# A change to a kernel

A Trainium2 kernel in Tile for eight cores. Each change is traced through the code before it is run; then its result is given, and at the end why.

## The inputs

From the reference program:

~~~python
D_MODEL = 1024
BATCH = 1
SEQ = 256
DEPTH = 2
CHUNK = 64
Q_BLOCK = 128
D_FF = 2816
NORM_EPS = 1e-6
A_HEADS = 4
A_QK_DIM = 64
A_V_DIM = 2 * A_QK_DIM
A_WIDTH = A_HEADS * A_V_DIM
A_COLS = 3 * A_WIDTH
B_HEAD_DIM = 64
B_WIDTH = D_MODEL - A_WIDTH
B_HEADS = B_WIDTH // B_HEAD_DIM
B_DECAY_RANK = 64
B_A_RANK = 64
B_GATE_RANK = 128
B_VRES_RANK = 32
B_LN_EPS = 64e-5
B_COLS = 3 * B_WIDTH + B_DECAY_RANK + B_A_RANK + B_GATE_RANK
B_SPLITS = [B_WIDTH, 2 * B_WIDTH, 3 * B_WIDTH, 3 * B_WIDTH + B_DECAY_RANK,
            3 * B_WIDTH + B_DECAY_RANK + B_A_RANK]
EVEN_IN = A_COLS + B_COLS
C_HEADS = 4
C_QK_DIM = D_MODEL // C_HEADS
C_V_DIM = 2 * C_QK_DIM
C_QK_WIDTH = C_HEADS * C_QK_DIM
C_V_WIDTH = C_HEADS * C_V_DIM
ODD_IN = 2 * C_QK_WIDTH + 2 * C_V_WIDTH
N_EVEN = (DEPTH + 1) // 2
N_ODD = DEPTH // 2
kernel_name = 'hybrid_diffattn_rwkv7_retention_macaron'
~~~

The reference program's inputs, by name, type and shape, before any split over the cores:

~~~text
x: bfloat16 [1, 256, 1024]
norms: bfloat16 [2, 6, 1024]
ffn_wgu: bfloat16 [2, 2, 1024, 5632]
ffn_wd: bfloat16 [2, 2, 2816, 1024]
even_w_in: bfloat16 [1, 1024, 3328]
even_w_out: bfloat16 [1, 1024, 1024]
diff_lam: bfloat16 [1, 4, 64]
diff_subln: bfloat16 [1, 128]
rwkv_mu: bfloat16 [1, 1792]
rwkv_vec: bfloat16 [1, 7, 512]
rwkv_w_up: bfloat16 [1, 64, 512]
rwkv_a_up: bfloat16 [1, 64, 512]
rwkv_g_up: bfloat16 [1, 128, 512]
rwkv_v0: bfloat16 [0, 512]
rwkv_v_down: bfloat16 [0, 512, 32]
rwkv_v_up: bfloat16 [0, 32, 512]
odd_w_in: bfloat16 [1, 1024, 6144]
odd_w_out: bfloat16 [1, 2048, 1024]
~~~

## The kernel

This version passes the check below. Parts that the changes do not touch are left out, as marked.

~~~python
import math
import numpy as np
import ml_dtypes
import concourse.bass as bass
import concourse.tile as tile
from concourse import mybir
BF = mybir.dt.bfloat16
F32 = mybir.dt.float32
I32 = mybir.dt.int32
A = mybir.AluOpType
AF = mybir.ActivationFunctionType
NR = 8
SEQ = 256
D = 1024
T = 128
KT = 8
# ... lines 17 to 19 left out
def input_shard_spec():
    ax = ("core_a", "core_b", "hbm")
    return {
        "ffn_wd": (None, None, ax, None),
        "odd_w_out": (None, ax, None),
        "rwkv_w_up": (None, None, ax),
        "rwkv_a_up": (None, None, ax),
        "rwkv_g_up": (None, None, ax),
        "rwkv_vec": (None, None, ax),
    }
def _shared_consts():
# ... lines 31 to 44 stand in the diff
    i = np.arange(SEQ, dtype=np.float64)
    dist = np.abs(i[:, None] - i[None, :])
    allowed = (i[None, :] // 64) <= (i[:, None] // 64)
    for c in range(NR):
# ... lines 49 to 54 left out
        dm = np.where(allowed, np.exp(math.log(g) * dist), 0.0) / 16.0
# ... lines 56 to 60 left out
class Conductor:
    def __init__(self, filler):
        self.streams, self.events, self.pe, self.filler = [], {}, 0.0, filler
    def add(self, gen, ready):
        self.streams.append([gen, ready, None])
    def run(self):
        self.streams += self.events.pop("stopped", [])
        while self.streams:
# ... lines 69 to 87 left out
            elif r[0] == "wait":
# ... lines 89 to 98 left out
class K:
    def __init__(self, tc, ins, outs):
        self.tc, self.nc, self.ins, self.outs = tc, tc.nc, ins, outs
    def wt(self, H, shape, dt, tag, bufs=1):
        return self.work.tile(shape, dt, tag=f"{tag}{H}", name=f"{tag}{H}", bufs=bufs)
    def pmm(self, H, dt=F32):
        return self.ps.tile([128, 512 if dt is F32 else 1024], dt, tag=f"mm{H}", name=f"mm{H}", bufs=2)
    def pst(self, H, dt=F32):
        return self.ps.tile([128, 512 if dt is F32 else 1024], dt, tag=f"st{H}", name=f"st{H}", bufs=1)
    def pat(self, H, dt=F32):
        return self.ps.tile([128, 512 if dt is F32 else 1024], dt, tag="at", name="at", bufs=1)
    def rsq(self, H, src, parts, n, scale, eps, tag):
        nc = self.nc
        ln = self.wt(H, [128, n], F32, tag + "l")[0:parts, :]
        out = self.wt(H, [128, n], F32, tag + "o")[0:parts, :]
        if eps is None:
            nc.scalar.activation(ln, src, AF.Ln, scale=scale)
        else:
            nc.scalar.activation(ln, src, AF.Ln, scale=scale, bias=eps[0:parts, :])
        nc.scalar.activation(out, ln, AF.Exp, scale=-0.5)
        return out
    def sigm(self, out, src, tmp, nbias=None, scale=-1.0):
        nc = self.nc
        if nbias is None:
            nc.scalar.activation(tmp, src, AF.Exp, scale=scale)
        else:
            nc.scalar.activation(tmp, src, AF.Exp, scale=scale, bias=nbias)
        n = tmp.shape[0]
        nc.scalar.activation(tmp, tmp, AF.Ln, bias=self.one1[0:n, :])
        nc.scalar.activation(out, tmp, AF.Exp, scale=-1.0)
    def wdma(self, out, in_):
        i = self.nc.sync.dma_start(out=out, in_=in_)
        if self.paced is not None:
            if len(self.paced) >= 3:
                self.tc.add_manual_dep(
                    i.ins, self.paced[-3].ins.name,
                    mybir.DependencyInfo(mybir.DependencyClass.Sync, mybir.DependencyReason.DATA),
                    reason="pace weight loads")
            self.paced.append(i)
    def load_all(self):
        nc, ins, W, C = self.nc, self.ins, self.wp, self.cp
# ... lines 140 to 146 stand in the diff
        nc.scalar.dma_start(out=sc[:, 0:512], in_=shared[:, 0:512])
        nc.scalar.dma_start(out=nrow[:], in_=ins["norms"].rearrange("l i (k p) -> (l i k) p", p=128))
        nc.scalar.dma_start(out=xa[1][:], in_=ins["x"][0, 128:256, :])
        pid = nc.sync.partition_id()
        h = pid // 2
        m = pid % 2
        self.wgu, self.wd = {}, {}
        self.paced = None
        def ffn_gu(l, i, split):
            wg = W.tile([128, KT, 2 * FF], BF, tag="wgu", name=f"wgu{l}{i}", bufs=2)
# ... lines 157 to 171 left out
        for H in range(2):
            self.wdma(out=xo[16 * H:16 * H + 16, :], in_=ins["x"][0, bass.ds(pid * 16 + 128 * H, 16), :])
        ffn_d(0, 0)
        prow = C.tile([32, 128], BF, name="prow")
# ... lines 176 to 194 stand in the diff
        self.wdma(out=pc[:], in_=percore[bass.ds(pid, 1), :, :].rearrange("o p c -> p (o c)"))
        self.biasA, self.biasB = pc[:, 0:128], pc[:, 128:384]
        self.dmask = [pc[:, 384:512], pc[:, 512:640]]
        lamr = C.tile([1, 256], BF, name="lamr")
# ... lines 199 to 217 stand in the diff
            s = src[0, :, 3072:3328] if off is None else src[0, :, bass.ds(off, n)]
            self.wdma(out=we[:, :, dst:dst + n], in_=s.rearrange("(k p) c -> p k c", p=128))
        self.we = we
        woe = W.tile([128, D], BF, name="woe")
        self.wdma(out=woe[0:64, :], in_=ins["even_w_out"][0, bass.ds(pid * 64, 64), :])
        self.wdma(out=woe[64:128, :], in_=ins["even_w_out"][0, bass.ds(512 + pid * 64, 64), :])
# ... lines 224 to 229 left out
        self.wdma(out=woo[:], in_=ins["odd_w_out"][0].rearrange("(j p) c -> p j c", p=128))
# ... lines 231 to 239 left out
    def prep_small(self):
        nc, C, W = self.nc, self.cp, self.work
# ... lines 242 to 248 left out
    def prep_x(self):
        nc, C = self.nc, self.cp
# ... lines 251 to 254 left out
        for H in range(2):
# ... lines 256 to 259 left out
            nc.scalar.activation(x2[:], x[:], AF.Square)
            self.x2.append(x2)
    def prep_even(self):
        nc, C, W = self.nc, self.cp, self.work
        pt = self.pat(1, BF)
# ... lines 265 to 282 stand in the diff
        nc.vector.tensor_mul(lp[:, 0, :], lr[:, 0, :], lr[:, 1, :])
        nc.vector.tensor_mul(lp[:, 1, :], lr[:, 2, :], lr[:, 3, :])
        ls = C.tile([1, 2], F32, name="ls")
        nc.vector.reduce_sum(ls[:], lp[:], axis=mybir.AxisListType.X)
        nc.scalar.activation(ls[:], ls[:], AF.Exp)
        lam = C.tile([1, 1], F32, name="lam")
        nc.vector.scalar_tensor_tensor(lam[:], ls[:, 1:2], -1.0, ls[:, 0:1], A.mult, A.add)
        nc.vector.tensor_scalar(lam[:], lam[:], -1.0, -0.2, A.mult, A.add)
        onef = C.tile([1, 128], F32, name="onef")
        nc.vector.memset(onef[:], 1.0)
        pl = self.pat(1)
        nc.tensor.matmul(pl[:, 0:1], lhsT=onef[:], rhs=lam[:], start=True, stop=True)
# ... lines 295 to 301 stand in the diff
        x = self.xin[H]
        sq = self.work.tile([128, D], BF, tag="junk", name="fsq")
        ss = self.wt(H, [128, 1], F32, "fss")
        nc.scalar.activation(sq[:], x[:], AF.Square, accum_out=ss[:])
        rs = self.rsq(H, ss[:], 128, 1, 1.0 / D, self.eps6, "fr")
# ... lines 307 to 322 left out
    def mmk(self, out, w, c0, n, h):
        for k in range(KT):
            self.nc.tensor.matmul(out, lhsT=w[:, k, c0:c0 + n], rhs=h(k), start=(k == 0), stop=(k == KT - 1))
    def out_proj(self, H, lhs_list, rhs_list, extra=None):
# ... lines 327 to 329 left out
        for hb in range(2):
            ps = self.pmm(H)
# ... lines 332 to 347 left out
    def exchange_rs(self, key, part, n=128):
        cc = self.cc
        land = self.lands[key]
        lv = land[:].rearrange("p (r f) -> p r f", r=NR)
        sem = self.sems.pop(0)
        inc = cc.remote_dma_broadcast_einops(lv, part[:], remote_sem=sem, rearrange="R p S f -> S p R f")
        cc.wait_inc(sem, inc, acquire=[land[:]])
        return lv
    def exchange_ag(self, key, src, n):
        cc = self.cc
        land = self.lands[key]
        lv = land[:].rearrange("p (r f) -> p r f", r=NR)
        sem = self.sems.pop(0)
        inc = cc.remote_dma_broadcast_einops(lv, src, remote_sem=sem, repeat="R p f -> S p R f")
        cc.wait_inc(sem, inc, acquire=[land[:]])
        return lv
    def reduce_norm(self, H, lv, gi, gnext, key, scale=None):
# ... lines 365 to 372 left out
        S = self.wt(H, [128, KT, 48], BF, "S48")
# ... lines 374 to 384 left out
        ps = self.pat(H)
# ... lines 386 to 390 left out
        rs = self.rsq(H, ps[:, 0:16], 128, 16, 1.0 / D, self.eps6, "r1")
# ... lines 392 to 405 left out
        xg = self.wt(H, [128, KT, 16], F32, "xg")
        gb2 = self.g[:, gnext[0], gnext[1], :].unsqueeze(2).to_broadcast([128, KT, 16])
        nc.vector.tensor_tensor(xg[:], x[:], gb2, A.mult)
        hs = self.wt(H, [128, KT, 16], BF, "hs")
        nc.vector.tensor_tensor(hs[:], xg[:], rs2.unsqueeze(1).to_broadcast([128, KT, 16]), A.mult)
# ... lines 411 to 417 stand in the diff
        yield (300, 2300 + 1700)
        return lambda k: hv[:, :, k, :]
    def ffn(self, l, i, h, H):
# ... lines 421 to 441 left out
        part = yield from self.out_proj(H, [wd[0:sz, j, :] for j, sz in enumerate(FSZ)],
                                        [act[0:sz, j, :] for j, sz in enumerate(FSZ)])
# ... lines 444 to 469 stand in the diff
        pscs = self.pat(H)
        for mp in range(2):
            psc = pscs[:, mp * 256:mp * 256 + 256]
            for kb in range(nk):
                nc.tensor.matmul(psc[:, kb * 128:(kb + 1) * 128], lhsT=qk[64 * mp:64 * mp + 64, 0, :],
                                 rhs=self.kT[kb][64 * mp:64 * mp + 64, :], start=True, stop=True)
            s = self.wt(H, [128, 256], F32, "s")[:, 0:nk * 128]
            nc.vector.scalar_tensor_tensor(s, psc[:, 0:nk * 128], 0.125, bias, A.mult, A.add)
# ... lines 478 to 484 stand in the diff
            rc = self.wt(H, [128, 1], F32, f"rc{mp}")
# ... lines 486 to 495 stand in the diff
        for kb in range(nk):
            nc.tensor.transpose(ptp[:, kb * 128:(kb + 1) * 128], p[:, kb * 128:(kb + 1) * 128], self.ident[:])
        pT = self.wt(H, [128, 256], BF, "pT")[:, 0:nk * 128]
        nc.scalar.copy(pT, ptp[:, 0:nk * 128])
        yield (64 * nk, 600)
# ... lines 501 to 504 left out
        sq = self.wt(H, [128, 128], BF, "asq")
# ... lines 506 to 509 left out
        rs = self.rsq(H, ss[:], 128, 1, 1.0 / 128, self.eps6, "ar")
        dg = self.wt(H, [128, 128], BF, "dg")
        nc.vector.tensor_scalar(dg[:], self.ident[:], rs, None, A.mult)
        yield (64 * nk, 2000)
        pr = self.pat(H)
        nc.tensor.matmul(pr[0:64, 0:128], lhsT=oa[:], rhs=dg[:], start=True, stop=True)
# ... lines 516 to 750 stand in the diff
        qk = E.tile([128, 4, T], BF, name=f"oqk{H}")
        ps = self.pmm(H)
        for c in range(4):
            self.mmk(ps[:, c * 128:(c + 1) * 128], wo, c * 128, 128, h)
# ... lines 755 to 769 left out
        sg = self.wt(H, [128, 256], F32, "e0")
        self.sigm(sg[:], psg[:, 0:256], sg[:])
        nc.vector.tensor_tensor(sg[:], sg[:], psg[:, 0:256], A.mult)
        nk = H + 1
        if H == 1:
            yield ("wait", "oqk0")
# ... lines 776 to 785 left out
        py = self.pmm(H)
# ... lines 787 to 790 left out
        sq = self.wt(H, [128, 2, T], BF, "pT")
        nc.scalar.activation(sq[:].rearrange("p a t -> p (a t)"), py[:, 0:256], AF.Square)
        yield (128 * nk, 500)
        pq = self.pst(H)
# ... lines 795 to 801 left out
        lv = self.exchange_rs(("r", 1, 1, H), part, 144)
        yield (512, 2500)
        return lv
    def odd_scale(self, H):
        def go(lv):
# ... lines 807 to 815 left out
            rs = self.rsq(H, sp[:].rearrange("p h t -> p (h t)"), 128, 64, 1.0 / 512, self.eps6, "or")
# ... lines 817 to 829 left out
    def finish(self, H):
        nc, W = self.nc, self.work
# ... lines 832 to 839 left out
        lv = self.exchange_ag(("a", 1, 2, H), o[:], 128)
        dst = self.outs[0][0, H * 128:(H + 1) * 128, :].rearrange("(r t) (k d) -> (t k) r d", t=16, k=KT)
        (nc.sync if H == 0 else nc.scalar).dma_start(out=dst, in_=lv)
    def run(self):
        from contextlib import ExitStack
        tc, nc = self.tc, self.nc
        with ExitStack() as st:
# ... lines 847 to 855 left out
            for l in range(2):
                for s in range(3):
                    for H in range(2):
                        n = NR * (144 if (l == 1 and s == 1) else 128)
                        self.lands["r", l, s, H] = self.lp.tile([128, n], BF, name=f"lr{l}{s}{H}")
                    for H in range(2):
# ... lines 862 to 867 stand in the diff
                self.sems = list(cc.sems)
                cst = self.cp.tile([128, 3], F32, name="cst")
                for i, val in enumerate((1.0, 1e-6, 64e-5)):
                    nc.vector.memset(cst[:, i:i + 1], val)
                self.one1, self.eps6, self.eps5 = (cst[:, i:i + 1] for i in range(3))
# ... lines 873 to 875 left out
                self.mixT = [self.ep.tile([128, T], BF, name=f"mix{H}") for H in range(2)]
                cond = Conductor(self.keep_warm)
                self.dummy = self.ps.tile([128, 512], F32, tag="dm", name="dm", bufs=1)
                cond.add(self.main(0), 4500)
                cond.add(self.main(1), 7000)
                with tc.manual_schedule(engines=MANUAL):
                    cond.run()
                cond.filler = lambda gap: None
                cond.run()
                cond.filler = self.keep_warm
# ... lines 886 to 895 stand in the diff
        return lv
    def keep_warm(self, gap):
        for _ in range(int(gap * FILL / 230)):
            self.nc.tensor.matmul(self.dummy[:], lhsT=self.ident, rhs=self.sc[:, 0:512], start=True, stop=True)
    def main(self, H):
        h = yield from self.first_h(H)
        for l in range(2):
# ... lines 903 to 912 stand in the diff
            else:
                lv = yield from self.odd(H, h)
            h = yield from self.reduce_norm(H, lv, (l, 3), (l, 4), (l, 1), self.odd_scale(H) if l else None)
            lv = yield from self.ffn(l, 1, h, H)
            h = yield from self.reduce_norm(H, lv, (l, 5), (1, 0) if l == 0 else None, (l, 2))
# ... lines 918 to 920 left out
~~~

## The check

Each version is built for the chip and then run in the instruction-level simulator with its race detector on. The run must end, and the outputs must be finite and agree with the reference within bounds. A version can fail by a data race, a semaphore race, a deadlock, NaN or inf, wrong values, a read of memory that it has not written, or a refusal by the build. The simulator fills memory that was never written with NaN and refuses most reads of bytes that still belong to an earlier tile. Tile gives a tile its slot at its first write; tiles of one tag take their slots in the order in which the code first writes them, while other ready work may be reordered; a deadlock over slots is found when the kernel is built.

## Change 1, to the kernel above

~~~diff
--- before.py
+++ after.py
@@ -31,14 +31,14 @@
     p = np.arange(128)
     ident = np.eye(128, dtype=np.float32)
     ones = np.ones((128, 128), np.float32)
-    cent = np.zeros((128, 64), np.float32)
-    cent[:64] = np.eye(64) - 1.0 / 64
+    blk64 = (p[:, None] // 64 == p[None, :] // 64).astype(np.float32)
+    cent = ident - blk64 / 64
     strict_u = (p[:, None] < p[None, :]).astype(np.float32)
     incl_u = (p[:, None] <= p[None, :]).astype(np.float32)
     strict_l = strict_u.T
     blk16 = (p[:, None] // 16 == p[None, :] // 16).astype(np.float32)
     parts = [ident, ones, cent, strict_u, incl_u, strict_l, strict_u * blk16, strict_l * blk16]
-    parts.append(strict_l * (1 - blk16))
+    parts += [strict_l * (1 - blk16), blk64]
     return np.concatenate(parts, axis=1).astype(ml_dtypes.bfloat16)
 def _core_consts():
     out = np.zeros((NR, 128, 640), np.float32)
@@ -140,7 +140,7 @@
         shared = nc.inline_tensor(_shared_consts(), name="shared_consts")
         percore = nc.inline_tensor(_core_consts(), name="core_consts")
         xa = [self.work.tile([128, D], BF, tag="big", name=f"xin{H}", bufs=4) for H in range(2)]
-        sc = C.tile([128, 1088], BF, name="sc")
+        sc = C.tile([128, 1280], BF, name="sc")
         nrow = C.tile([96, 128], BF, name="nrow")
         xo = C.tile([32, D], BF, name="xo")
         nc.sync.dma_start(out=xa[0][:], in_=ins["x"][0, 0:128, :])
@@ -176,19 +176,18 @@
         nc.gpsimd.memset(prow[:], 0.0)
         mu = ins["rwkv_mu"]
         q = nc.sync
-        self.wdma(out=prow[0:1, 0:64], in_=mu[0:1, bass.ds(pid * 64, 64)])
-        self.wdma(out=prow[0:1, 64:128], in_=mu[0:1, bass.ds(512 + pid * 64, 64)])
-        self.wdma(out=prow[1:2, 0:64], in_=mu[0:1, bass.ds(1024 + pid * 64, 64)])
-        self.wdma(out=prow[1:2, 64:128], in_=mu[0:1, 1536:1600])
-        self.wdma(out=prow[2:3, 0:64], in_=mu[0:1, 1600:1664])
-        self.wdma(out=prow[3:4, :], in_=mu[0:1, 1664:1792])
-        self.wdma(out=prow[4:11, 0:64], in_=ins["rwkv_vec"][0, :, :])
-        self.wdma(out=prow[11:12, 0:64], in_=ins["diff_subln"][0:1, bass.ds(m * 64, 64)])
-        wup = C.tile([128, 64], BF, name="wup")
-        aup = C.tile([64, 64], BF, name="aup")
+        two = lambda ap, n: ap.unsqueeze(1).to_broadcast([n, 2, 64])
+        for i in range(3):
+            self.wdma(out=prow[i:i + 1, :].rearrange("o (a c) -> o a c", a=2),
+                      in_=two(mu[0:1, bass.ds(512 * i + pid * 64, 64)], 1))
+        self.wdma(out=prow[3:5, :], in_=mu[0:1, 1536:1792].rearrange("o (a c) -> (o a) c", a=2))
+        self.wdma(out=prow[5:12, :].rearrange("o (a c) -> o a c", a=2), in_=two(ins["rwkv_vec"][0, :, :], 7))
+        self.wdma(out=prow[12:13, 0:64], in_=ins["diff_subln"][0:1, bass.ds(m * 64, 64)])
+        wup = C.tile([64, 64], BF, name="wup")
+        aup = C.tile([128, 64], BF, name="aup")
         gup = C.tile([128, 64], BF, name="gup")
-        self.wdma(out=wup[64:128, :], in_=ins["rwkv_w_up"][0])
-        self.wdma(out=aup[:], in_=ins["rwkv_a_up"][0])
+        self.wdma(out=wup[:], in_=ins["rwkv_w_up"][0])
+        self.wdma(out=aup[64:128, :], in_=ins["rwkv_a_up"][0])
         self.wdma(out=gup[:], in_=ins["rwkv_g_up"][0])
         self.wup, self.aup, self.gup = wup, aup, gup
         pc = C.tile([128, 640], F32, name="pc")
@@ -199,19 +198,18 @@
         self.wdma(out=lamr[:], in_=ins["diff_lam"][0].rearrange("(o a) b -> o (a b)", o=1))
         self.nrow, self.prow, self.lamr = nrow, prow, lamr
         self.paced = []
-        self.wdma(out=sc[:, 512:1088], in_=shared[:, 512:1088])
+        self.wdma(out=sc[:, 512:1280], in_=shared[:, 512:1280])
         self.xin, self.xo, self.sc = xa, xo, sc
         self.ident = sc[:, 0:128]
         self.ones = sc[:, 128:256]
-        self.cent = sc[0:64, 256:320]
-        self.su_iu = sc[:, 320:576]
-        self.sl = sc[:, 576:704]
-        self.su_sl16 = sc[:, 704:960]
-        self.sl16 = sc[:, 832:960]
-        self.off16 = sc[:, 960:1088]
+        self.cent = sc[:, 256:384]
+        self.su_iu = sc[:, 384:640]
+        self.su_sl16 = sc[:, 768:1024]
+        self.off16 = sc[:, 1024:1152]
+        self.blk64 = sc[:, 1152:1280]
         we = W.tile([128, KT, 1024], BF, tag="win", name="we")
         src = ins["even_w_in"]
-        cols = [(384, 1536 + pid * 64, 64), (448, 2048 + pid * 64, 64), (512, 2560 + pid * 64, 64), (576, None, 256),
+        cols = [(576, None, 256), (448, 2048 + pid * 64, 64), (384, 1536 + pid * 64, 64), (512, 2560 + pid * 64, 64),
                 (0, h * 128, 128), (128, 512 + h * 128, 128), (256, 1024 + pid * 64, 64),
                 (320, 1024 + h * 128 + (1 - m) * 64, 64)]
         for dst, off, n in cols:
@@ -265,18 +263,18 @@
         nc.tensor.transpose(pt[:, 0:32], self.prow[:], self.ident[0:32, 0:32])
         pv = C.tile([128, 32], F32, name="pv")
         nc.vector.tensor_copy(pv[:], pt[:, 0:32])
-        one_m = C.tile([128, 4], F32, name="one_m")
-        nc.vector.tensor_scalar(one_m[:], pv[:, 0:4], -1.0, 1.0, A.mult, A.add)
+        one_m = C.tile([128, 5], F32, name="one_m")
+        nc.vector.tensor_scalar(one_m[:], pv[:, 0:5], -1.0, 1.0, A.mult, A.add)
         self.mu, self.one_m = pv, one_m
-        v = lambda i: pv[0:64, 4 + i:5 + i]
-        hw = C.tile([64, 4], F32, name="hw")
+        v = lambda i: pv[:, 5 + i:6 + i]
+        hw = C.tile([128, 4], F32, name="hw")
         nc.vector.tensor_scalar(hw[:, 0:1], v(0), -1.0, None, A.mult)
         nc.vector.tensor_scalar(hw[:, 1:2], v(1), -1.0, None, A.mult)
         nc.vector.tensor_scalar(hw[:, 2:3], v(3), -1.0, 1.0, A.mult, A.add)
         self.w0n, self.a0n, self.kaq = (hw[:, i:i + 1] for i in range(3))
         self.kk_g, self.ka, self.rk_g, self.lnw, self.lnb = v(2), v(3), v(4), v(5), v(6)
         sl = C.tile([64, 1], F32, name="sl")
-        nc.vector.tensor_scalar(sl[:], pv[0:64, 11:12], 0.8, None, A.mult)
+        nc.vector.tensor_scalar(sl[:], pv[0:64, 12:13], 0.8, None, A.mult)
         self.subln = sl[:]
         lp = C.tile([1, 2, 64], F32, name="lp")
         lr = self.lamr[:].rearrange("o (a b) -> o a b", a=4)
@@ -295,7 +293,7 @@
         nlam = C.tile([128, 1], F32, name="nlam")
         nc.vector.tensor_copy(nlam[:], pl[:, 0:1])
         self.nlam = nlam[:]
-        self.zerof = C.tile([64, 128], F32, name="zerof")
+        self.zerof = C.tile([128, 128], F32, name="zerof")
         nc.vector.memset(self.zerof[:], 0.0)
     def first_h(self, H):
         nc = self.nc
@@ -411,7 +409,11 @@
         nc.scalar.activation(self.x2[H][:], x[:], AF.Square)
         lv = self.exchange_ag(("a",) + key + (H,), hs[:].rearrange("p k t -> p (k t)"), 128)
         hv = lv.rearrange("p r (k t) -> p r k t", k=KT)
-        if gnext[1] == 2:
+        if gnext == (0, 2):
+            nc.vector.tensor_copy(self.hcj[:, :, 1 + H * 128:129 + H * 128].rearrange("p k (r t) -> p k r t", r=NR),
+                                  lv.rearrange("p r (k t) -> p k r t", k=KT))
+            self.hc[H] = lambda k: self.hcj[:, k, 1 + H * 128:129 + H * 128]
+        elif gnext[1] == 2:
             hc = self.work.tile([128, KT, NR, 16], BF, tag="big", name="hc", bufs=4)
             nc.vector.tensor_copy(hc[:], lv.rearrange("p r (k t) -> p k r t", k=KT))
             self.hc[H] = lambda k: hc[:, k, :, :].rearrange("p r t -> p (r t)")
@@ -444,26 +446,27 @@
         lv = self.exchange_rs(("r", l, 2 * i, H), part)
         yield (770, 2300)
         return lv
-    def even_a(self, H, h):
-        nc, W, E = self.nc, self.work, self.ep
-        if H == 1:
-            yield ("wait", ("A", 0))
-        we = self.we
+    def a_proj(self, H, h):
+        nc, E, we = self.nc, self.ep, self.we
         qk = E.tile([128, 2, T], BF, name=f"qk{H}")
-        ps = self.pat(H)
+        v = E.tile([128, 128], BF, name=f"va{H}")
+        ps = self.pst(0) if H == 0 else self.pat(H)
         self.mmk(ps[:, 0:128], we, 0, 128, h)
+        yield (520, 0)
         self.mmk(ps[:, 128:256], we, 128, 128, h)
+        yield (520, 0)
         for k in range(KT):
             nc.tensor.matmul(ps[:, 256:384], lhsT=self.hc[H](k), rhs=we[:, k, 256:384], start=(k == 0), stop=(k == KT - 1))
         nc.scalar.copy(qk[:].rearrange("p a t -> p (a t)"), ps[:, 0:256])
-        v = E.tile([128, 128], BF, name=f"va{H}")
         nc.scalar.copy(v[:], ps[:, 256:384])
-        self.kT[H], self.vA[H] = qk[:, 1, :], v
-        yield (1600, 500)
-        if H == 0:
-            yield ("set", "qk0", 0)
-        else:
-            pass
+        self.qA[H], self.kT[H], self.vA[H] = qk, qk[:, 1, :], v
+        yield (520, 500)
+    def a_core(self, H):
+        nc = self.nc
+        if H == 1:
+            yield ("wait", ("A", 0))
+            yield from self.a_proj(1, self.hh[1])
+        qk = self.qA[H]
         nk = H + 1
         bias = self.biasA if H == 0 else self.biasB
         es, cs = [], []
@@ -478,7 +481,7 @@
             mx = self.wt(H, [128, 1], F32, "mx")
             nc.vector.reduce_max(mx[:], s, axis=mybir.AxisListType.X)
             nmx = self.wt(H, [128, 1], F32, "nmx")
-            nc.vector.tensor_scalar(nmx[:], mx[:], -1.0, None, A.mult)
+            nc.gpsimd.tensor_scalar(nmx[:], mx[:], -1.0, None, A.mult)
             e = self.wt(H, [128, 256], F32, f"e{mp}")[:, 0:nk * 128]
             sm = self.wt(H, [128, 1], F32, f"sm{mp}")
             nc.scalar.activation(e, s, AF.Exp, bias=nmx[:], accum_out=sm[:])
@@ -486,10 +489,10 @@
             nc.vector.reciprocal(rc[:], sm[:])
             es.append(e)
             cs.append(rc)
-        yield (64 * 2 * nk, 4000)
-        nc.vector.tensor_scalar(cs[1][:], cs[1][:], self.nlam, None, A.mult)
+        yield (64 * 2 * nk, 3000)
+        nc.gpsimd.tensor_scalar(cs[1][:], cs[1][:], self.nlam, None, A.mult)
         t = self.wt(H, [128, 256], F32, "s")[:, 0:nk * 128]
-        nc.vector.tensor_scalar(t, es[1], cs[1][:], None, A.mult)
+        nc.gpsimd.tensor_scalar(t, es[1], cs[1][:], None, A.mult)
         p = self.wt(H, [128, 256], BF, "pp")[:, 0:nk * 128]
         nc.vector.scalar_tensor_tensor(p, es[0], cs[0][:], t, A.mult, A.add)
         ptp = self.pat(H, BF)
@@ -516,235 +519,257 @@
         nc.vector.tensor_scalar(self.mixT[H][0:64, :], pr[0:64, 0:128], self.subln, None, A.mult)
         yield (64, 300)
         yield ("set", ("A", H), 0)
-    def even_b(self, H, h):
+    ZT = {"wa": (576, 128), "k": (448, 64), "r": (384, 64), "v": (512, 64), "g": (704, 128)}
+    def zproj(self, H, t, h):
+        z = self.z[t]
+        c0, n = self.ZT[t]
+        if n == 128:
+            if H == 0:
+                self.mmk(z[:, 0:129], self.we, c0, n, lambda k: self.hcj[:, k, 0:129])
+            else:
+                self.mmk(z[:, 129:257], self.we, c0, n, h)
+        else:
+            self.mmk(z[64 * H:64 * H + 64, 0:129], self.we, c0, n, lambda k: self.hcj[:, k, 128 * H:128 * H + 129])
+    def even_first(self, h):
+        self.z = {"wa": self.pmm(0), "k": self.pmm(0)}
+        rv = self.pmm(1)
+        self.z["r"], self.z["v"] = rv[:, 0:129], rv[:, 256:385]
+        self.z["g"] = self.pmm(1)
+        yield from self.a_proj(0, h)
+        for t in ("wa", "k", "r", "v", "g"):
+            self.zproj(0, t, h)
+            yield (530, 0)
+    def shifted(self, t, i, n, out):
+        nc, z = self.nc, self.z[t]
+        za = self.wt("J", [128, n], F32, f"za{n}", 2)
+        nc.scalar.mul(za[:], z[:, 1:n + 1], self.one_m[:, i:i + 1])
+        nc.vector.scalar_tensor_tensor(out[:], z[:, 0:n], self.mu[:, i:i + 1], za[:], A.mult, A.add)
+        return out
+    def even_b(self):
         nc, E = self.nc, self.ep
-        we = self.we
         ct = EXPH
-        zt = {}
-        if H == 0:
-            self.zprev = {}
-        else:
-            yield ("wait", "z0")
-        tiles = ((384, 128), (512, 128), (640, 64), (704, 128))
-        f32 = lambda tag: self.wt(H, [64, T], F32, tag)
-        def zproj(t):
-            c0, n = tiles[t]
-            ps = self.pmm(H)
-            self.mmk(ps[0:n, 0:128], we, c0, n, h)
-            zb = E.tile([128, 1 + T], F32, name=f"zb{H}{t}")
-            if H == 0:
-                nc.vector.memset(zb[:, 0:1], 0.0)
-                self.zprev[t] = zb
-            else:
-                nc.vector.tensor_copy(zb[0:n, 0:1], self.zprev[t][0:n, T:T + 1])
-            nc.scalar.copy(zb[0:n, 1:T + 1], ps[0:n, 0:128])
-            za = self.wt(H, [128, T], F32, "za", 4)
-            nc.scalar.mul(za[0:n, :], ps[0:n, 0:128], self.one_m[0:n, t:t + 1])
-            zt[t] = (zb, za)
-        def shift(t, p0, p1, out):
-            zb, za = zt[t]
-            nc.vector.scalar_tensor_tensor(out, zb[p0:p1, 0:T], self.mu[p0:p1, t:t + 1], za[p0:p1, :], A.mult, A.add)
-            return out
-        zproj(1)
-        xw = self.wt(H, [128, T], F32, "xw")
-        shift(1, 64, 128, xw[64:128, :])
-        tw = self.wt(H, [128, T], BF, "tw")
-        self.sigm(xw[64:128, :], xw[64:128, :], xw[64:128, :], scale=-2.0)
-        nc.vector.tensor_scalar(tw[64:128, :], xw[64:128, :], 2.0, -1.0, A.mult, A.add)
+        h = self.hh[1]
+        jt = lambda tag, dt=F32, n=T, bufs=1: self.wt("J", [128, n], dt, tag, bufs)
+        halves = ((0, slice(0, 64)), (1, slice(64, 128)))
+        self.zproj(1, "wa", h)
+        xs = self.shifted("wa", 3, 256, jt("xs", BF, 256))
+        tf = jt("tf", F32, 256)
+        tw = jt("tw", BF, 256)
+        self.sigm(tf[0:64, :], xs[0:64, :], tf[0:64, :], scale=-2.0)
+        nc.vector.tensor_scalar(tw[0:64, :], tf[0:64, :], 2.0, -1.0, A.mult, A.add)
         yield (520, 0)
-        zproj(2)
-        xa = self.wt(H, [64, T], BF, "xa")
-        shift(2, 0, 64, xa[:])
+        self.zproj(1, "k", h)
+        k = self.shifted("k", 1, T, jt("k"))
+        sq = jt("ksq", BF)
+        nc.scalar.activation(sq[:], k[:], AF.Square, scale=self.kk_g)
         yield (520, 0)
-        zproj(0)
-        k = shift(0, 64, 128, E.tile([64, T], F32, name=f"k{H}")[:])
-        kkr = f32("kkr")
-        nc.vector.tensor_scalar(kkr[:], k, self.kk_g, None, A.mult)
-        sq = self.wt(H, [64, T], BF, "ksq")
-        nc.scalar.activation(sq[:], kkr[:], AF.Square)
-        r = shift(0, 0, 64, E.tile([64, T], F32, name=f"r{H}")[:])
-        yield (520, 300)
-        pu = self.pst(H)
-        nc.tensor.matmul(pu[0:64, 0:128], lhsT=self.wup[64:128, :], rhs=tw[64:128, :], start=True, stop=True)
-        th = f32("wth")
-        pkk = self.pmm(H)
-        nc.tensor.matmul(pkk[0:64, 128:256], lhsT=self.aup[:], rhs=xa[:], start=True, stop=True)
-        nc.tensor.matmul(pkk[0:64, 0:128], lhsT=self.ones[0:64, 0:64], rhs=sq[:], start=True, stop=True)
-        self.sigm(th[:], pu[0:64, 0:128], th[:], nbias=self.w0n)
-        S = E.tile([64, 1 + T], F32, name=f"S{H}")
-        nc.vector.memset(S[:, 0:1], 0.0)
+        self.zproj(1, "r", h)
+        yield (520, 0)
+        self.zproj(1, "v", h)
+        r = self.shifted("r", 0, T, jt("r"))
+        v = self.shifted("v", 2, T, jt("v"))
+        yield (520, 0)
+        pu = self.pmm(0)
+        for H, hs in halves:
+            nc.tensor.matmul(pu[hs, 0:128], lhsT=self.wup[:], rhs=tw[0:64, H * 128:H * 128 + 128], start=True, stop=True)
+        pa = self.pst(1)
+        for H, hs in halves:
+            nc.tensor.matmul(pa[hs, 0:128], lhsT=self.aup[64:128, :], rhs=xs[64:128, H * 128:H * 128 + 128],
+                             start=True, stop=True)
+        nc.tensor.matmul(pa[:, 128:256], lhsT=self.blk64, rhs=sq[:], start=True, stop=True)
+        th = jt("th")
+        self.sigm(th[:], pu[:, 0:128], th[:], nbias=self.w0n)
+        S = jt("S", F32, 1 + T)
+        nc.gpsimd.memset(S[:, 0:1], 0.0)
         nc.vector.tensor_tensor_scan(S[:, 1:T + 1], th[:], self.zerof[:], 0.0, A.add, A.add)
-        bm = E.tile([64, 2], F32, name=f"bm{H}")
+        bm = jt("bm", F32, 2)
         nc.vector.tensor_scalar(bm[:, 0:1], S[:, 64:65], ct, None, A.mult)
         nc.vector.tensor_scalar(bm[:, 1:2], S[:, 64:65], -ct, None, A.mult)
-        av = f32("av")
-        self.sigm(av[:], pkk[0:64, 128:256], av[:], nbias=self.a0n)
-        ep = E.tile([64, 1 + T], F32, name=f"ep{H}")
+        rm = jt("rm")
+        nc.vector.tensor_scalar(rm[:], pa[:, 128:256], 1e-24, None, A.max)
+        rn = self.rsq("J", rm[:], 128, T, 1.0, None, "rn")
+        av = jt("av")
+        self.sigm(av[:], pa[:, 0:128], av[:], nbias=self.a0n)
+        ep = jt("ep", F32, 1 + T)
         nc.scalar.activation(ep[:], S[:], AF.Exp, bias=bm[:, 0:1], scale=-ct)
-        en = f32("en")
+        en = jt("en")
         nc.scalar.activation(en[:], S[:, 1:T + 1], AF.Exp, bias=bm[:, 1:2], scale=ct)
-        kf = f32("kf")
-        nc.vector.tensor_scalar(kf[:], av[:], self.ka, self.kaq, A.mult, A.add)
-        rm = f32("rm")
-        nc.vector.tensor_scalar(rm[:], pkk[0:64, 0:128], 1e-24, None, A.max)
-        rn = self.rsq(H, rm[:], 64, T, 1.0, None, "rn")
-        yield (200, 0)
-        zproj(3)
-        yield (520, 0)
-        if H == 0:
-            yield ("set", "z0", 0)
-        v = shift(1, 0, 64, E.tile([64, T], F32, name=f"v{H}")[:])
-        vb = self.wt(H, [64, T], BF, "vb")
-        nc.vector.tensor_copy(vb[:], v)
-        kk = f32("kk")
-        nc.vector.tensor_mul(kk[:], kkr[:], rn)
-        ar = E.tile([64, 2, T], BF, name=f"ar{H}")
-        bk = E.tile([64, 2, T], BF, name=f"bk{H}")
-        b = f32("b")
+        kk = jt("kk")
+        nc.vector.scalar_tensor_tensor(kk[:], k[:], self.kk_g, rn, A.mult, A.mult)
+        b = jt("b")
         nc.vector.tensor_mul(b[:], kk[:], av[:])
-        nc.vector.tensor_mul(ar[:, 0, :], kk[:], ep[:, 0:T])
-        nc.vector.tensor_mul(bk[:, 0, :], b[:], en[:])
-        nc.vector.tensor_mul(ar[:, 1, :], r, ep[:, 1:T + 1])
-        kp = f32("kp")
-        nc.vector.tensor_mul(kp[:], k, kf[:])
-        nc.vector.tensor_mul(bk[:, 1, :], kp[:], en[:])
-        yield (1, 3200)
-        arf = ar[:].rearrange("p a t -> p (a t)")
-        ps1 = self.pmm(H)
-        nc.tensor.matmul(ps1[:, 0:256], lhsT=bk[:, 0, :], rhs=arf, start=True, stop=True)
-        nc.tensor.matmul(ps1[:, 256:384], lhsT=ar[:, 0, :], rhs=bk[:, 0, :], start=True, stop=True)
-        UT = self.wt(H, [128, 2, 128], BF, "UT", 2)
-        nc.vector.tensor_mul(UT[:, 0, :], ps1[:, 0:128], self.su_sl16[:, 0:128])
-        nc.vector.tensor_mul(UT[:, 1, :], ps1[:, 256:384], self.sl16[:])
-        ps2 = self.pmm(H)
-        nc.tensor.matmul(ps2[:, 0:256], lhsT=bk[:, 1, :], rhs=arf, start=True, stop=True)
-        NM = self.wt(H, [128, 128], BF, "NM", 2)
-        UR = E.tile([128, 128], BF, name=f"UR{H}")
-        To = self.wt(H, [128, 128], BF, "To")
-        AR = E.tile([128, 256], BF, name=f"AR{H}")
-        vc = E.tile([128, 64], BF, name=f"vc{H}")
-        nw = 64 * (H + 1)
-        yield (330, 600)
+        ar = jt("ar", BF, 256)
+        bk = jt("bk", BF, 256)
+        nc.vector.tensor_mul(ar[:, 0:128], kk[:], ep[:, 0:T])
+        nc.vector.tensor_mul(bk[:, 0:128], b[:], en[:])
+        nc.vector.tensor_mul(ar[:, 128:256], r[:], ep[:, 1:T + 1])
+        kf = jt("kf")
+        nc.gpsimd.tensor_scalar(kf[:], av[:], self.ka, self.kaq, A.mult, A.add)
+        kp = jt("kp")
+        nc.gpsimd.tensor_mul(kp[:], k[:], kf[:])
+        nc.vector.tensor_mul(bk[:, 128:256], kp[:], en[:])
+        rk = jt("rk", BF)
+        rr = jt("rr")
+        nc.gpsimd.tensor_scalar(rr[:], r[:], self.rk_g, None, A.mult)
+        nc.gpsimd.tensor_mul(rk[:], rr[:], kp[:])
+        vb = jt("vb", BF)
+        nc.gpsimd.tensor_copy(vb[:], v[:])
+        yield (300, 0)
+        self.zproj(1, "g", h)
+        xg = self.shifted("g", 4, 256, jt("xg", F32, 256))
+        yield (520, 3000)
+        ps1, ps2 = [self.pmm(0), self.pmm(1)], [None, None]
+        UT = jt("UT", BF, 512, 2)
+        for H, hs in halves:
+            nc.tensor.matmul(ps1[H][:, 0:256], lhsT=bk[hs, 0:128], rhs=ar[hs, :], start=True, stop=True)
+            nc.tensor.matmul(ps1[H][:, 256:384], lhsT=ar[hs, 0:128], rhs=bk[hs, 0:128], start=True, stop=True)
+        quad = lambda t: t.rearrange("p (h a t) -> p h a t", h=2, a=2)
+        m16 = self.su_sl16.rearrange("p (a t) -> p a t", a=2)
+        for H in range(2):
+            nc.vector.tensor_tensor(quad(UT[:])[:, H], ps1[H][:].rearrange("p (a t) -> p a t", a=4)[:, 0:4:2, :], m16, A.mult)
+        for H, hs in halves:
+            ps2[H] = self.pmm(H)
+            nc.tensor.matmul(ps2[H][:, 0:256], lhsT=bk[hs, 128:256], rhs=ar[hs, :], start=True, stop=True)
+        NM = jt("NM", BF, 256, 2)
+        To, UR = jt("To", BF, 256), jt("UR", BF, 256)
+        AR = jt("AR", BF, 512)
+        vc = jt("vc", BF)
+        X = jt("X", BF, 192)
+        sg = jt("sg", BF, 256)
+        hh = lambda t, H, n=128: t[:, H * n:(H + 1) * n]
+        ib = self.ident.unsqueeze(1).to_broadcast([128, 2, 128])
+        two = lambda t: t.rearrange("p (h t) -> p h t", h=2)
+        yield (300, 700)
         for step in range(3):
-            U, Tt = UT[:, 0, :], UT[:, 1, :]
-            pq = self.pmm(H)
-            nc.tensor.matmul(pq[:, 0:128], lhsT=Tt, rhs=U, start=True, stop=True)
-            nc.tensor.matmul(pq[:, 128:256], lhsT=U, rhs=Tt, start=True, stop=True)
+            U = lambda H: UT[:, H * 256:H * 256 + 128]
+            Tt = lambda H: UT[:, H * 256 + 128:H * 256 + 256]
+            pq = [self.pst(0), self.pst(1)]
+            for H in range(2):
+                nc.tensor.matmul(pq[H][:, 0:128], lhsT=Tt(H), rhs=U(H), start=True, stop=True)
+                nc.tensor.matmul(pq[H][:, 128:256], lhsT=U(H), rhs=Tt(H), start=True, stop=True)
             if step == 0:
-                nc.vector.tensor_tensor(NM[:], self.ident, U, A.subtract)
-                nc.vector.tensor_mul(To[:], ps1[:, 256:384], self.off16)
-                nc.vector.tensor_mul(UR[:], ps1[:, 128:256], self.su_iu[:, 128:256])
-                nc.vector.tensor_mul(AR[:], ps2[:, 0:256], self.su_iu[:])
-            UT = self.wt(H, [128, 2, 128], BF, "UT", 2)
-            nc.scalar.copy(UT[:].rearrange("p a t -> p (a t)"), pq[:, 0:256])
-            yield (128, 500)
-            pn = self.pst(H)
-            nc.tensor.matmul(pn[:, 0:128], lhsT=UT[:, 1, :], rhs=NM[:], start=True, stop=True)
-            if step == 0:
-                nc.tensor.matmul(pn[:, 128:192], lhsT=vb[:], rhs=self.cent, start=True, stop=True)
-            NM2 = self.wt(H, [128, 128], BF, "NM", 2)
-            nc.vector.tensor_tensor(NM2[:], pn[:, 0:128], NM[:], A.add)
+                nc.vector.tensor_tensor(two(NM[:]), ib, quad(UT[:])[:, :, 0, :], A.subtract)
+                for H in range(2):
+                    nc.vector.tensor_mul(hh(AR, H, 256), ps2[H][:, 0:256], self.su_iu)
+                for H in range(2):
+                    nc.vector.tensor_mul(hh(To, H), ps1[H][:, 256:384], self.off16)
+                for H in range(2):
+                    nc.vector.tensor_mul(hh(UR, H), ps1[H][:, 128:256], self.su_iu[:, 128:256])
+            UT = jt("UT", BF, 512, 2)
+            for H in range(2):
+                nc.scalar.copy(hh(UT, H, 256), pq[H][:, 0:256])
+            yield (260, 600)
+            pn = self.ps.tile([128, 512], F32, tag="dm", name="pn", bufs=1)
+            for H in range(2):
+                nc.tensor.matmul(hh(pn, H), lhsT=UT[:, H * 256 + 128:H * 256 + 256], rhs=hh(NM, H), start=True, stop=True)
+            NM2 = jt("NM", BF, 256, 2)
+            nc.vector.tensor_tensor(NM2[:], pn[:, 0:256], NM[:], A.add)
             NM = NM2
             if step == 0:
-                nc.scalar.copy(vc[:], pn[:, 128:192])
-                rk = self.wt(H, [64, T], BF, "rk")
-                nc.vector.scalar_tensor_tensor(rk[:], r, self.rk_g, kp[:], A.mult, A.mult)
+                pvc = self.pmm(0)
+                nc.tensor.matmul(pvc[:, 0:128], lhsT=vb[:], rhs=self.cent, start=True, stop=True)
+                nc.scalar.copy(vc[:], pvc[:, 0:128])
             elif step == 1:
-                px = self.pmm(H)
-                nc.tensor.matmul(px[:, 0:64], lhsT=AR[:, 0:128], rhs=vc[:], start=True, stop=True)
-                if H == 1:
-                    nc.tensor.matmul(px[:, 64:128], lhsT=ar[:, 0, :], rhs=self.ident[0:64, 0:64], start=True, stop=True)
-                X = self.wt(H, [128, nw], BF, "X")
-                nc.vector.tensor_copy(X[:], px[:, 0:nw])
-        yield (64, 350)
-        pp = self.pmm(H)
-        nc.tensor.matmul(pp[:, 0:128], lhsT=To[:], rhs=NM[:], start=True, stop=True)
-        nc.tensor.matmul(pp[:, 128:256], lhsT=NM[:], rhs=To[:], start=True, stop=True)
-        P = self.wt(H, [128, 2, 128], BF, "UT", 2)
-        nc.scalar.copy(P[:].rearrange("p a t -> p (a t)"), pp[:, 0:256])
-        py1 = self.pst(H)
-        nc.tensor.matmul(py1[:, 0:nw], lhsT=NM[:], rhs=X[:], start=True, stop=True)
-        y = self.wt(H, [128, nw], BF, "ys", 2)
-        nc.vector.tensor_copy(y[:], py1[:, 0:nw])
-        yield (190, 450)
+                px = self.pmm(1)
+                for H in range(2):
+                    nc.tensor.matmul(px[:, H * 64:H * 64 + 64], lhsT=AR[:, H * 256:H * 256 + 128], rhs=vc[:, H * 64:H * 64 + 64],
+                                     start=True, stop=True)
+                nc.tensor.matmul(px[:, 128:192], lhsT=ar[64:128, 0:128], rhs=self.ident[64:128, 64:128], start=True, stop=True)
+                nc.vector.tensor_copy(X[:], px[:, 0:192])
+        yield (130, 400)
+        cols = (slice(0, 64), slice(64, 192))
+        def evac(P, pp, n):
+            for H in range(2):
+                nc.scalar.copy(P[:, H * 256:H * 256 + n], pp[H][:, 0:n])
+        pp = [self.pst(0), self.pst(1)]
+        for H in range(2):
+            nc.tensor.matmul(pp[H][:, 0:128], lhsT=hh(To, H), rhs=hh(NM, H), start=True, stop=True)
+            nc.tensor.matmul(pp[H][:, 128:256], lhsT=hh(NM, H), rhs=hh(To, H), start=True, stop=True)
+        P = jt("UT", BF, 512, 2)
+        evac(P, pp, 256)
+        py1 = self.pmm(0)
+        for H in range(2):
+            nc.tensor.matmul(py1[:, cols[H]], lhsT=hh(NM, H), rhs=X[:, cols[H]], start=True, stop=True)
+        y = jt("ys", BF, 192, 2)
+        nc.vector.tensor_copy(y[:], py1[:, 0:192])
+        yield (400, 500)
         for lev in range(3):
-            p2 = None
             if lev < 2:
-                p2 = self.pmm(H)
-                nc.tensor.matmul(p2[:, 0:128], lhsT=P[:, 1, :], rhs=P[:, 0, :], start=True, stop=True)
-                if lev == 0:
-                    nc.tensor.matmul(p2[:, 128:256], lhsT=P[:, 0, :], rhs=P[:, 1, :], start=True, stop=True)
-            pyl = self.pst(H)
-            nc.tensor.matmul(pyl[:, 0:nw], lhsT=P[:, 0, :], rhs=y[:], start=True, stop=True)
+                p2 = [self.pst(0), self.pst(1)]
+                for H in range(2):
+                    P0, P1 = P[:, H * 256:H * 256 + 128], P[:, H * 256 + 128:H * 256 + 256]
+                    nc.tensor.matmul(p2[H][:, 0:128], lhsT=P1, rhs=P0, start=True, stop=True)
+                    if lev == 0:
+                        nc.tensor.matmul(p2[H][:, 128:256], lhsT=P0, rhs=P1, start=True, stop=True)
+            pyl = self.pmm(0)
+            for H in range(2):
+                nc.tensor.matmul(pyl[:, cols[H]], lhsT=P[:, H * 256:H * 256 + 128], rhs=y[:, cols[H]], start=True, stop=True)
             if lev < 2:
-                P = self.wt(H, [128, 2, 128], BF, "UT", 2)
-                n = 256 if lev == 0 else 128
-                nc.scalar.copy(P[:].rearrange("p a t -> p (a t)")[:, 0:n], p2[:, 0:n])
-            y2 = self.wt(H, [128, nw], BF, "ys", 2)
+                P = jt("UT", BF, 512, 2)
+                evac(P, p2, 256 if lev == 0 else 128)
+            y2 = jt("ys", BF, 192, 2)
             if lev == 0:
-                nc.vector.tensor_tensor(y2[:], y[:], pyl[:, 0:nw], A.subtract)
+                nc.vector.tensor_tensor(y2[:], y[:], pyl[:, 0:192], A.subtract)
             elif lev == 1:
-                nc.vector.tensor_tensor(y2[:], y[:], pyl[:, 0:nw], A.add)
+                nc.vector.tensor_tensor(y2[:], y[:], pyl[:, 0:192], A.add)
             else:
-                nc.vector.scalar_tensor_tensor(y2[:], pyl[:, 0:nw], -1.0, y[:], A.mult, A.subtract)
+                nc.vector.scalar_tensor_tensor(y2[:], pyl[:, 0:192], -1.0, y[:], A.mult, A.subtract)
             y = y2
-            yield (190 if lev < 2 else 64, 400)
+            yield (400 if lev < 2 else 130, 400)
             if lev == 0:
-                pb = self.pst(H)
-                nc.tensor.matmul(pb[0:64, 0:128], lhsT=self.ones[0:64, 0:64], rhs=rk[:], start=True, stop=True)
-                bonus = E.tile([64, T], F32, name=f"bonus{H}")
-                nc.vector.tensor_mul(bonus[:], pb[0:64, 0:128], v)
-                xg = self.wt(H, [128, T], F32, "xgg")
-                zb, za = zt[3]
-                nc.vector.scalar_tensor_tensor(xg[:], zb[:, 0:T], self.mu[:, 3:4], za[:], A.mult, A.add)
-                sg = self.wt(H, [128, T], BF, "sg")
+                pb = self.pmm(1)
+                nc.tensor.matmul(pb[:, 0:128], lhsT=self.blk64, rhs=rk[:], start=True, stop=True)
+                bonus = jt("bonus")
+                nc.vector.tensor_mul(bonus[:], pb[:, 0:128], v[:])
                 self.sigm(sg[:], xg[:], xg[:])
-        SA = y[:, 0:64]
-        if H == 1:
-            pq = self.pmm(H)
-            nc.tensor.matmul(pq[0:64, 0:128], lhsT=y[:, 64:128], rhs=UR[:], start=True, stop=True)
-            Q = self.wt(H, [64, 128], BF, "Q")
-            nc.vector.tensor_tensor(Q[:], pq[0:64, 0:128], ar[:, 1, :], A.add)
-            yield (64, 350)
-            yield ("wait", "Sf")
-            el = self.wt(H, [64, 1], F32, "el")
-            nc.scalar.activation(el[:], bm[:, 1:2], AF.Exp)
-            S0 = E.tile([64, 64], BF, name="S0")
-            nc.vector.tensor_scalar(S0[:], self.Sf[:], el[:], None, A.mult)
-        py = self.pmm(H)
-        nc.tensor.matmul(py[0:64, 0:128], lhsT=vc[:], rhs=AR[:, 128:256], start=True, stop=False)
-        nc.tensor.matmul(py[0:64, 0:128], lhsT=SA, rhs=UR[:], start=False, stop=(H == 0))
-        if H == 1:
-            nc.tensor.matmul(py[0:64, 0:128], lhsT=S0[:], rhs=Q[:], start=False, stop=True)
-        sqy = self.wt(H, [64, T], BF, "sqy")
-        nc.scalar.activation(sqy[:], py[0:64, 0:128], AF.Square)
-        yield (128, 450)
-        pv = self.pst(H)
-        nc.tensor.matmul(pv[0:64, 0:128], lhsT=self.ones[0:64, 0:64], rhs=sqy[:], start=True, stop=True)
-        nc.tensor.matmul(pv[0:64, 128:256], lhsT=self.gup[:], rhs=sg[:], start=True, stop=True)
-        rs = self.rsq(H, pv[0:64, 0:128], 64, T, 1.0 / 64, self.eps5, "rv")
-        yn = f32("yn")
-        nc.vector.tensor_tensor(yn[:], py[0:64, 0:128], rs, A.mult)
-        nc.vector.tensor_scalar(yn[:], yn[:], self.lnw, self.lnb, A.mult, A.add)
-        nc.vector.tensor_add(yn[:], yn[:], bonus[:])
-        nc.vector.tensor_tensor(self.mixT[H][64:128, :], yn[:], pv[0:64, 128:256], A.mult)
-        yield (128, 1700)
-        yield ("set", ("B", H), 0)
-        if H == 0:
-            ptb = self.pmm(H, BF)
-            nc.tensor.transpose(ptb[:, 0:64], bk[:, 0, :], self.ident[0:64, 0:64])
-            nc.tensor.transpose(ptb[:, 64:128], bk[:, 1, :], self.ident[0:64, 0:64])
-            bkt = self.wt(H, [128, 128], BF, "bkt")
-            nc.vector.tensor_copy(bkt[:], ptb[:, 0:128])
-            yield (64, 400)
-            pst = self.pmm(H)
-            nc.tensor.matmul(pst[0:64, 0:64], lhsT=bkt[:, 64:128], rhs=vc[:], start=True, stop=False)
-            nc.tensor.matmul(pst[0:64, 0:64], lhsT=bkt[:, 0:64], rhs=SA, start=False, stop=True)
-            Sf = E.tile([64, 64], F32, name="Sf")
-            nc.vector.tensor_scalar(Sf[:], pst[0:64, 0:64], ep[:, T:T + 1], None, A.mult)
-            self.Sf = Sf
-            yield (64, 300)
-            yield ("set", "Sf", 0)
+                ptb = self.pmm(1, BF)
+                nc.tensor.transpose(ptb[:, 0:64], bk[0:64, 0:128], self.ident[0:64, 0:64])
+                nc.tensor.transpose(ptb[:, 64:128], bk[0:64, 128:256], self.ident[0:64, 0:64])
+                bkt = jt("bkt", BF)
+                nc.vector.tensor_copy(bkt[:], ptb[:, 0:128])
+                el = jt("el", F32, 2)
+                nc.scalar.activation(el[:, 0:1], bm[:, 1:2], AF.Exp)
+                nc.gpsimd.tensor_copy(el[64:128, 1:2], ep[0:64, T:T + 1])
+                nc.gpsimd.tensor_mul(el[64:128, 0:1], el[64:128, 0:1], el[64:128, 1:2])
+                nc.gpsimd.tensor_scalar(bonus[:], bonus[:], self.lnb, None, A.add)
+                yield (200, 0)
+            elif lev == 1:
+                pg = self.ps.tile([128, 512], F32, tag="dm", name="pg", bufs=1)
+                for H, hs in halves:
+                    nc.tensor.matmul(pg[hs, 0:128], lhsT=self.gup[:], rhs=sg[:, H * 128:H * 128 + 128], start=True, stop=True)
+                g = jt("gate")
+                nc.scalar.copy(g[:], pg[:, 0:128])
+                nc.gpsimd.tensor_mul(bonus[:], bonus[:], g[:])
+                yield (130, 0)
+        pst = self.pmm(1)
+        nc.tensor.matmul(pst[64:128, 0:64], lhsT=bkt[:, 64:128], rhs=vc[:, 0:64], start=True, stop=False)
+        nc.tensor.matmul(pst[64:128, 0:64], lhsT=bkt[:, 0:64], rhs=y[:, 0:64], start=False, stop=True)
+        pQ = self.pst(0)
+        nc.tensor.matmul(pQ[64:128, 0:128], lhsT=y[:, 128:192], rhs=hh(UR, 1), start=True, stop=True)
+        S0 = jt("S0", BF, 64)
+        nc.vector.tensor_scalar(S0[64:128, :], pst[64:128, 0:64], el[64:128, 0:1], None, A.mult)
+        Q = jt("Q", BF)
+        nc.vector.tensor_tensor(Q[64:128, :], pQ[64:128, 0:128], ar[64:128, 128:256], A.add)
+        py = self.pmm(0)
+        for H, hs in halves:
+            nc.tensor.matmul(py[hs, 0:128], lhsT=vc[:, H * 64:H * 64 + 64], rhs=AR[:, H * 256 + 128:H * 256 + 256],
+                             start=True, stop=False)
+            nc.tensor.matmul(py[hs, 0:128], lhsT=y[:, H * 64:H * 64 + 64], rhs=hh(UR, H), start=False, stop=(H == 0))
+        yield (500, 500)
+        nc.tensor.matmul(py[64:128, 0:128], lhsT=S0[64:128, :], rhs=Q[64:128, :], start=False, stop=True)
+        sqy = jt("sqy", BF)
+        nc.scalar.activation(sqy[:], py[:, 0:128], AF.Square)
+        yg = jt("yg")
+        nc.vector.scalar_tensor_tensor(yg[:], py[:, 0:128], self.lnw, g[:], A.mult, A.mult)
+        yield (64, 450)
+        pv = self.pst(1)
+        nc.tensor.matmul(pv[:, 0:128], lhsT=self.blk64, rhs=sqy[:], start=True, stop=True)
+        rs = self.rsq("J", pv[:, 0:128], 128, T, 1.0 / 64, self.eps5, "rv")
+        nc.vector.tensor_tensor(yg[:], yg[:], rs, A.mult)
+        for H, hs in halves:
+            nc.vector.tensor_tensor(self.mixT[H][64:128, :], yg[hs, :], bonus[hs, :], A.add)
+        yield (64, 1500)
+        yield ("set", "B", 0)
     def odd(self, H, h):
         nc, W, E = self.nc, self.work, self.ep
         wo = self.wo
@@ -862,6 +887,9 @@
                         self.lands["a", l, s, H] = self.lp.tile([128, NR * 128], BF, name=f"la{l}{s}{H}")
             outs = [t[:] for t in self.lands.values()]
             self.hc = {}
+            self.qA, self.hh = {}, {}
+            self.hcj = self.ep.tile([128, KT, 257], BF, name="hcj")
+            nc.gpsimd.memset(self.hcj[:, :, 0:1], 0.0)
             self.kT, self.vA, self.okT, self.ov = {}, {}, {}, {}
             with tc.collective(replica_groups=[list(range(8))], shared_outs=outs, sems=24) as cc:
                 self.cc = cc
@@ -886,10 +914,12 @@
                 with tc.manual_schedule(engines=MANUAL):
                     cond.run()
     def mixer_even(self, H, h):
-        yield ("spawn", self.even_b(H, h))
-        yield ("spawn", self.even_a(H, h))
+        if H == 0:
+            yield ("spawn", self.a_core(0))
+            yield ("spawn", self.even_b())
+            yield ("spawn", self.a_core(1))
         yield ("wait", ("A", H))
-        yield ("wait", ("B", H))
+        yield ("wait", "B")
         part = yield from self.out_proj(H, [self.woe], [self.mixT[H][:]])
         lv = self.exchange_rs(("r", 0, 1, H), part)
         yield (256, 2300)
@@ -903,10 +933,12 @@
             lv = yield from self.ffn(l, 0, h, H)
             if l == 0 and H == 0:
                 self.prep_x()
+                self.prep_even()
             h = yield from self.reduce_norm(H, lv, (l, 1), (l, 2), (l, 0))
             if l == 0:
+                self.hh[H] = h
                 if H == 0:
-                    self.prep_even()
+                    yield from self.even_first(h)
                 yield ("stop",)
                 lv = yield from self.mixer_even(H, h)
                 yield ("stop",)
~~~

### Trace

1. Hunks in order.
 - `_shared_consts`: `cent` becomes 128x128, `blk64` is appended; ten parts of 128 columns, 1280 in all. `sc` grows to match.
 - `load_all`: `prow` rows are renumbered and doubled across partitions; `wup` and `aup` swap partition halves; `sc` slices and the `we` load order change.
 - `prep_even`: `one_m`, `hw`, `zerof` widen to 128 partitions.
 - `reduce_norm`: for `gnext == (0, 2)` it writes `self.hcj`.
 - `even_a` becomes `a_proj` plus `a_core`; some operations move to gpsimd.
 - `even_b` becomes one joint stream for both halves, with SBUF tags ending in "J", PSUM tags mm0, mm1, st0, st1, and now tag `dm` for `pn` and `pg`.
 - `run`: `hcj`, `qA`, `hh` are made. `mixer_even` and `main`: new spawns and a new wait on "B".

2. Constants. Offsets: ident 0, ones 128, cent 256, strict_u 384, incl_u 512, strict_l 640, strict_u16 768, strict_l16 896, off16 1024, blk64 1152. `su_iu = sc[:, 384:640]`, `su_sl16 = sc[:, 768:1024]`, `off16 = sc[:, 1024:1152]` and `blk64 = sc[:, 1152:1280]` agree. The two loads cover 0:512 and 512:1280, so every byte is written.

3. `prow`. Rows 0 to 2 hold the doubled mu for r, k, v; rows 3 and 4 hold mu 1536:1792; rows 5 to 11 hold the seven vectors; row 12 holds subln. `shifted` uses index 3 for wa, 1 for k, 0 for r, 2 for v and 4 for g; `v(i)` starts at column 5 and `sl` reads 12. wa covers `we` columns 576:704, with decay in partitions 0:64 and a in 64:128. `wup` at 0:64 meets `tw[0:64]`, and `aup[64:128]` meets `xs[64:128]`. These fit.

4. `hcj` has 257 columns; column 0 is zeroed by the gpsimd memset, H=0 fills 1:129 and H=1 fills 129:257. `zproj(0,"wa")` takes columns 0:129, so its output is 129 wide; the H=1 call writes 129:257 from `h`. Is `shifted` with n=256 inside that? It reads 1:257 and 0:256, all written. For k, r and v, H=1 takes columns 128:257 onto partitions 64:128. r and v share one bank at columns 0:129 and 256:385, but each group finishes before the next opens, and `first_mm` clears bits rather than data, so finished sums survive (the Trainium skill, PSUM).

5. Do the held z tiles starve main(1)? `even_first` takes both mm0 slots and both mm1 slots, and they are freed only by `shifted` in `even_b`, which needs `self.hh[1]`. If main(1) opened a `pmm(1)` in its first FFN after `rv` and `g` were written, there would be a cycle. Stream 0 first pays its 2300 exchange and the 2300 + 1700 of `reduce_norm`, while main(1) starts only 2500 later, so its FFN matmuls are probably written earlier. The conductor's choosing lines are left out; this stays possible, not shown. main(1)'s `reduce_norm` uses `pat`, which nothing in `even_first` holds.

6. Rotation inside `even_b`, tag mm0: wa, k, pu, ps1[0], ps2[0], pvc, py1 and so on. `pu` needs wa, read by `shifted`; ps1[0] needs k, read before it; ps2[0] needs pu, read by `sigm`; pvc needs ps1[0] or ps2[0], whose last reads (`To`, `UR`, `AR`) are in step 0 above it. On mm1: rv, g, ps1[1], ps2[1], px. ps1[1] needs r and v to be read, and ps2[1] needs the read of g. This closes.

7. Operand checks. `scalar_tensor_tensor(out[:], z[:, 0:n], ..., za[:])` has one PSUM tensor input. The gpsimd operations in `a_core` and `even_b` read `mx`, `cs`, `es`, `av`, `k`, `r`, `bonus`, `g`, `ep`; all are SBUF. `mixT[0][64:128]` is written from `yg[0:64]` and `bonus[0:64]`, two inputs in one quadrant.

8. Tag `dm`. The unchanged line is `self.dummy = self.ps.tile([128, 512], F32, tag="dm", name="dm", bufs=1)`, one slot and one bank. New are `pn = self.ps.tile([128, 512], F32, tag="dm", name="pn", bufs=1)` in each of three steps and `pg` at lev 1. Could the eight banks hold another? mm0 2, mm1 2, st0 1, st1 1, at 1, dm 1 make 8, so the sharing is deliberate. The question is when `dummy` gives the slot up.

9. Who accesses `dummy`? `keep_warm` does, with `self.nc.tensor.matmul(self.dummy[:], ...)`. `Conductor(self.keep_warm)` is the filler of the first run. The second run has `cond.filler = lambda gap: None`. Then comes `cond.filler = self.keep_warm` and directly `with tc.manual_schedule(engines=MANUAL): cond.run()`. The diff's context shows no line between that makes a new `dummy`, and `keep_warm` itself makes none. So one tile object is written in run 1 and again in run 3.

10. Where do `pn` and `pg` fall? `main` yields ("stop",) before and after `mixer_even`; `even_b` is spawned in `mixer_even`, so it is traced in run 2. First writes on the tag therefore go: dummy (run 1), pn (steps 0, 1, 2), pg, then more accesses of dummy (run 3).

11. Follow the slot. At its first filler matmul in run 1, dummy takes the only dm slot. Its release depends on all its accessors, the run-3 fillers included. At step 0 the write `nc.tensor.matmul(hh(pn, H), ...)` needs that slot. `NM2` reads `pn`, and after it follow `px`, `y`, `py`, `mixT` and `out_proj`. The run-3 fillers lie between the matmuls of the second FFN and the odd layer, in a hand-set PE order, and those matmuls need the mixer's result. The last filler thus stands behind matmuls that stand behind `pn`, and `pn` stands behind the last filler. That is a cycle.

12. Could the cycle be absent? Only if `keep_warm` issues nothing in run 1 or nothing in run 3. `int(gap * FILL / 230)` is zero only for small gaps; the value of FILL is left out. Run 1 has exchanges of 2300 and 4000 with only two streams, and run 3 has similar ones through the whole odd layer. At least one filler in each is to be expected.

13. Weighing. The arithmetic, slices and rotations of the joint mixer close. The mm1 holding of step 5 is possible but depends on unseen choosing. The single dm slot is a cycle on every schedule in which fillers exist on both sides of the mixer, and it is met when the kernel is built, before any value is computed. The forecast is a deadlock over the slot of tag `dm`, between `pn` and the later writes of `self.dummy`.

Verdict before the run: it deadlocks (chance of passing: 10 in 100).

### Result

The version deadlocked.

~~~text
concourse.bass_interp.DeadlockException: Deadlock detected!
Tile pn_985 (needed by I-986, InstMatmult from kernel.py::664) is waiting for a slot of tag 'dm' of pool 'ps' (bufs=1); all of that tag's slots are held by dm_260.
Tile UTJ_1045 (needed by I-1046, InstTensorCopy from kernel.py::660) is waiting for a slot of tag 'UTJ' (without tag= or offset=, a tile's tag is its name) of pool 'work' (bufs=2); all of that tag's slots are held by UTJ_972, UTJ_999.
Tile wgu11_239 (needed by I-240, InstDMACopy from kernel.py::130) is waiting for a slot of tag 'wgu' of pool 'w' (bufs=2); all of that tag's slots are held by wgu01_206, wgu10_219.
If the tiles on a line above must be live at the same time, raise bufs= for their tag or give some of them another tag.
Core 0, ins I-241, InstDMACopy from kernel.py::130 deadlocked waiting for instruction I-240, InstDMACopy from kernel.py::130 to start in instruction I-241
Core 0, ins I-242, InstDMACopy from kernel.py::130 deadlocked waiting for instruction I-241, InstDMACopy from kernel.py::130 to start in instruction I-242
Core 0, ins I-246, InstDMACopy from kernel.py::130 deadlocked waiting for instruction I-245, InstDMACopy from concourse/kernel
~~~

## Trying a fix

Step 11 found this fault: `pn_985`, first written by matmul I-986, waits for the one `dm` slot held by `dm_260`, which is `self.dummy`. `UTJ_1045` waits behind it, likely `wgu11_239` too; the message is cut at I-246. The third run needs its own dummy tile.

~~~diff
--- before.py
+++ after.py
@@ -912,4 +912,5 @@
                 cond.run()
                 cond.filler = self.keep_warm
+                self.dummy = self.ps.tile([128, 512], F32, tag="dm", name="dm", bufs=1)
                 with tc.manual_schedule(engines=MANUAL):
                     cond.run()
~~~

The first dummy now ends with the first run's fillers, so `pn` three times and then `pg` can take the slot, and the new dummy follows the copy that reads `pg`. That order has no way back, and PSUM stays at eight banks. `UTJ` turns over once `pn` is written. What remains is the risk of values or races in the joint mixer, which the deadlock kept from running; its slices and rotations close on reading. Chance of passing: 77 in 100.

The patched version passed the check.

The pass confirms that a tile of its own for the third run cures the deadlock, and that the joint mixer, its values included, passes the check. The patched version was not run on a chip. The new `self.dummy` waits only for the copy that reads `pg`, which sharing one bank requires, and no part of the change is given up. How many fillers each run issues stays unseen.

## Why change 1 failed

Tile releases a tile only after all its accessors, later writes through the same object included. On a tag with `bufs=1`, a tile written before and after another one therefore deadlocks when the later writes depend on that other tile, here through the hand-set PE order. Before the change, `dummy` was the only tile on `dm` in the printed lines, so holding the slot to the end blocked nothing.

On a chip. The build stops while the instructions are being ordered, so no program exists and nothing reaches a chip.

The trace in hindsight. Step 11 decided it: it follows the one slot from the first run's fillers through `pn` to the third run's, the pair the message prints. One statement in step 1 is false: `one_m` already had 128 partitions and only gains a fifth column; of the three tiles named there only `hw` and `zerof` widen from 64 partitions. Nothing in the forecast rests on it. Step 12 expected fillers on both sides of the mixer although FILL is left out. `dm_260` holding the slot confirms the first side; the pass after the third run got its own tile supports the other.

Step 5's doubt, four held mm slots, rested on the conductor's left-out choosing. The patched version keeps those lines and still builds, so that schedule is free of it. Step 6 walked the mm0 and mm1 rotations but not st0 and st1; the patched version has them unchanged.

To carry over. When a change puts new tiles on a one-slot tag, list every access of the tile already there, a helper's or filler's later calls included: if the old object is written again after the new tiles and that write depends on them, by data or by a fixed engine order, the slot cannot change hands.
